# Mixer schedule reordered: Q projected before U, attention split into eight four-head calls with hi/lo keys in one tile and the sink as an extra score column, gating driven from U's evacuation

A Trainium2 kernel in Tile, reviewed for correctness before it was run.

## The reference

~~~python
import math
import jax, jax.numpy as jnp
from jax import lax
import numpy as np
D_MODEL = 1024
BATCH = 1
SEQ = 256
DEPTH = 2
D_FF = 2816
HEAD_DIM = 64
N_Q_HEADS = 16
N_KV_HEADS = 2
Q_PER_KV = N_Q_HEADS // N_KV_HEADS
ATTN_WIDTH = N_Q_HEADS * HEAD_DIM
KV_WIDTH = N_KV_HEADS * HEAD_DIM
WINDOW = 128
ATTN_BLOCK = 128
SGU_CHUNK = 128
SGU_GROUPS = 8
SGU_GROUP_CH = 128
SGU_WIDTH = SGU_GROUPS * SGU_GROUP_CH
IN_SPLIT_SIZES = (ATTN_WIDTH, KV_WIDTH, KV_WIDTH, SGU_WIDTH, SGU_WIDTH, D_MODEL, D_MODEL)
IN_WIDTH = sum(IN_SPLIT_SIZES)
IN_SPLIT_POINTS = tuple(int(p) for p in np.cumsum(IN_SPLIT_SIZES)[:-1])
RMS_EPS = 1e-6
LN_EPS = 1e-5
MASK_VALUE = -1e30
kernel_name = "hybrid_swa_sink_gmlp_macaron_sandwich"
def rms_norm(x, g):
    x32 = x.astype(jnp.float32)
    y = x32 * lax.rsqrt(jnp.mean(x32 * x32, axis=-1, keepdims=True) + RMS_EPS)
    return (y * g.astype(jnp.float32)).astype(x.dtype)
def layer_norm(x, g, b):
    x32 = x.astype(jnp.float32)
    mu = jnp.mean(x32, axis=-1, keepdims=True)
    xc = x32 - mu
    y = xc * lax.rsqrt(jnp.mean(xc * xc, axis=-1, keepdims=True) + LN_EPS)
    return (y * g.astype(jnp.float32) + b.astype(jnp.float32)).astype(x.dtype)
def swiglu(x, w1, w2):
    g, u = jnp.split(x @ w1, 2, axis=-1)
    return (jax.nn.silu(g) * u) @ w2
def sliding_window_attention(q, k, v, sinks):
    B, S, _ = q.shape
    nb = S // ATTN_BLOCK
    qb = q.reshape(B, nb, ATTN_BLOCK, N_KV_HEADS, Q_PER_KV, HEAD_DIM).astype(jnp.float32)
    kb = k.reshape(B, nb, ATTN_BLOCK, N_KV_HEADS, HEAD_DIM)
    vb = v.reshape(B, nb, ATTN_BLOCK, N_KV_HEADS, HEAD_DIM)
    kpad = jnp.zeros_like(kb[:, :1])
    vpad = jnp.zeros_like(vb[:, :1])
    k2 = jnp.concatenate([jnp.concatenate([kpad, kb[:, :-1]], axis=1), kb], axis=2).astype(jnp.float32)
    v2 = jnp.concatenate([jnp.concatenate([vpad, vb[:, :-1]], axis=1), vb], axis=2).astype(jnp.float32)
    scale = 1.0 / math.sqrt(HEAD_DIM)
    scores = jnp.einsum('bnqgrd,bnkgd->bngrqk', qb, k2) * scale
    qi = jnp.arange(ATTN_BLOCK)[:, None]
    kj = jnp.arange(2 * ATTN_BLOCK)[None, :]
    rel = qi + ATTN_BLOCK - kj
    band = (rel >= 0) & (rel < WINDOW)
    blk = jnp.arange(nb)[:, None, None]
    valid = band[None] & ((blk > 0) | (kj[None] >= ATTN_BLOCK))
    scores = jnp.where(valid[None, :, None, None], scores, MASK_VALUE)
    sink = sinks.astype(jnp.float32).reshape(1, 1, N_KV_HEADS, Q_PER_KV, 1)
    m = jnp.maximum(scores.max(axis=-1), sink)
    p = jnp.exp(scores - m[..., None])
    probs = p / (p.sum(axis=-1) + jnp.exp(sink - m))[..., None]
    out = jnp.einsum('bngrqk,bnkgd->bnqgrd', probs, v2)
    return out.reshape(B, S, ATTN_WIDTH).astype(q.dtype)
def spatial_gating(u, v, ln_g, ln_b, w_s, b_s):
    B, S, _ = u.shape
    nc = S // SGU_CHUNK
    vn = layer_norm(v, ln_g, ln_b).reshape(B, nc, SGU_CHUNK, SGU_GROUPS, SGU_GROUP_CH)
    causal = jnp.tril(jnp.ones((SGU_CHUNK, SGU_CHUNK), dtype=bool))
    w = jnp.where(causal[None], w_s, jnp.zeros_like(w_s))
    s = jnp.einsum('gts,bnsgc->bntgc', w, vn) + b_s.T[None, None, :, :, None]
    return u * s.reshape(B, S, SGU_WIDTH)
def setup_inputs(seed: int = 0) -> dict:
    key = jax.random.key(seed)
    ks = iter(jax.random.split(key, 32))
    f32 = jnp.float32
    def nrm(shape, fan_in, scale=1.0):
        return jax.random.normal(next(ks), shape, f32) * (scale * fan_in ** -0.5)
    def gain(shape):
        return 1.0 + 0.05 * jax.random.normal(next(ks), shape, f32)
    L, D = DEPTH, D_MODEL
    return {
        "x": jax.random.normal(next(ks), (BATCH, SEQ, D), f32),
        "ffn1_pre_g": gain((L, D)),
        "ffn1_w1": nrm((L, D, 2 * D_FF), D),
        "ffn1_w2": nrm((L, D_FF, D), D_FF),
        "ffn1_post_g": gain((L, D)),
        "mix_pre_g": gain((L, D)),
        "w_in": nrm((L, D, IN_WIDTH), D),
        "attn_sinks": 0.5 * jax.random.normal(next(ks), (L, N_Q_HEADS), f32),
        "sgu_ln_g": gain((L, SGU_WIDTH)),
        "sgu_ln_b": 0.02 * jax.random.normal(next(ks), (L, SGU_WIDTH), f32),
        "sgu_w": nrm((L, SGU_GROUPS, SGU_CHUNK, SGU_CHUNK), SGU_CHUNK, 0.5),
        "sgu_b": gain((L, SGU_GROUPS, SGU_CHUNK)),
        "w_attn_branch": nrm((L, ATTN_WIDTH, D), ATTN_WIDTH),
        "w_sgu_branch": nrm((L, SGU_WIDTH, D), SGU_WIDTH),
        "w_out": nrm((L, D, D), D),
        "mix_post_g": gain((L, D)),
        "ffn2_pre_g": gain((L, D)),
        "ffn2_w1": nrm((L, D, 2 * D_FF), D),
        "ffn2_w2": nrm((L, D_FF, D), D_FF),
        "ffn2_post_g": gain((L, D)),
    }
def reference(x, ffn1_pre_g, ffn1_w1, ffn1_w2, ffn1_post_g, mix_pre_g, w_in, attn_sinks,
              sgu_ln_g, sgu_ln_b, sgu_w, sgu_b, w_attn_branch, w_sgu_branch, w_out, mix_post_g,
              ffn2_pre_g, ffn2_w1, ffn2_w2, ffn2_post_g):
    for l in range(DEPTH):
        h = rms_norm(x, ffn1_pre_g[l])
        x = x + 0.5 * rms_norm(swiglu(h, ffn1_w1[l], ffn1_w2[l]), ffn1_post_g[l])
        h = rms_norm(x, mix_pre_g[l])
        z = h @ w_in[l]
        q, k, v, u_s, v_s, g_a, g_b = jnp.split(z, IN_SPLIT_POINTS, axis=-1)
        y_attn = sliding_window_attention(q, k, v, attn_sinks[l])
        y_sgu = spatial_gating(jax.nn.gelu(u_s, approximate=False), jax.nn.gelu(v_s, approximate=False),
                               sgu_ln_g[l], sgu_ln_b[l], sgu_w[l], sgu_b[l])
        merged = (jax.nn.sigmoid(g_a) * (y_attn @ w_attn_branch[l])
                  + jax.nn.sigmoid(g_b) * (y_sgu @ w_sgu_branch[l]))
        x = x + rms_norm(merged @ w_out[l], mix_post_g[l])
        h = rms_norm(x, ffn2_pre_g[l])
        x = x + 0.5 * rms_norm(swiglu(h, ffn2_w1[l], ffn2_w2[l]), ffn2_post_g[l])
    return x
_drawn_inputs = setup_inputs
def setup_inputs(seed=0):
    import zlib
    import numpy as np
    out = dict(_drawn_inputs(seed))
    spreads = {}
    factors = {'attn_sinks': 4.665, 'sgu_ln_g': 3.855, 'sgu_ln_b': 8.0}
    for name, (base, spread) in spreads.items():
        noise = np.random.default_rng([zlib.crc32(name.encode()), seed]).standard_normal(out[name].shape)
        drawn = base * np.exp(spread * noise) if base else spread * noise
        out[name] = __import__('jax').numpy.asarray(drawn.astype(out[name].dtype))
    for name, factor in factors.items():
        out[name] = (out[name] * factor).astype(out[name].dtype)
    return out
~~~

## The kernel before

This version passed the check below.

Parts that the change does not touch are left out, as marked.

~~~python
from contextlib import ExitStack
import concourse.bass as bass
import concourse.tile as tile
from concourse import mybir
from concourse._compat import with_exitstack
from concourse.masks import make_identity
F32 = mybir.dt.float32
F32R = mybir.dt.float32r
I32 = mybir.dt.int32
AF = mybir.ActivationFunctionType
ALU = mybir.AluOpType
PSUM = bass.MemoryType.PSUM
P = 128
D = 1024
KD = D // P
S = 256
NT = S // P
F = 2816
FC = F // P
FA = 4
DEPTH = 2
NH = 16
NKV = 2
HD = 64
G = 8
RMS_EPS = 1e-6
LN_EPS = 1e-5
MASK = -1e30
RING = 9
RAW = 4
STAG = 4
AHEAD = 7
HOLD = 4
LEAD = (9, 7, 5, 2)
LEAD_MIX = (6, 5, 4, 3)
AMONG = {1: "m8", 3: "n8"}
TURN = 1
TURN1 = 1
WARM = (11, 6)
ATTEND = (27, 32, 38, 44, 50, 56)
GATING = (9, 10, 11, 12)
GATE = (31, 33)
@with_exitstack
def trunk(ctx: ExitStack, tc: tile.TileContext, a: dict, out: bass.AP):
    nc = tc.nc
    def pool(name, bufs, **kw):
        return ctx.enter_context(tc.tile_pool(name=name, bufs=bufs, **kw))
    const = pool("const", 1)
    rawp = pool("raw", RAW)
    ring = pool("ring", RING)
    xtp = pool("xt", 1)
    m8 = pool("m8", 6)
    n8 = pool("n8", 2)
    t4 = pool("t4", 2)
    t2 = pool("t2", 6)
    kvp = pool("kv", 1)
    gp = pool("gp", 2)
    lay = pool("lay", 1)
    tiny = pool("tiny", 4)
    tiny2 = pool("tiny2", 2)
    mm = pool("mm", 8, space=PSUM)
    ctx.enter_context(tc.manual_schedule())
    ids = [0]
    def new(p, shape, tag, dt=F32, **kw):
        ids[0] += 1
        return p.tile(shape, dt, tag=tag, name=f"{tag}_{ids[0]}", **kw)
# ... lines 67 to 70 left out
    class Stream:
        def __init__(self):
            self.src, self.where = [], []
            self.raw, self.split = {}, {}
            self.loaded = self.ready = 0
            self.free = RING
            self.rest = None
            self.slip = False
            self.gain = {}
        def add(self, src, where="ring"):
            self.src.append(src)
            self.where.append(where)
            return len(self.src) - 1
        def load(self, n):
            while self.loaded < min(n, len(self.src)):
                u = self.loaded
                self.raw[u] = new(rawp, [P, 1024], "raw")
                nc.sync.dma_start(self.raw[u], self.src[u])
                self.loaded += 1
        def first(self):
            self.raw[0] = new(rawp, [P, 1024], "raw")
            both = new(m8, [P, 2, 1024], "m8", F32R)
            self.split[0] = both[:, 0, :], both[:, 1, :]
            self.loaded = self.ready = 1
            for b in halves():
                nc.sync.dma_start(self.raw[0][:, b], self.src[0][:, b])
                yield
            for i in range(2):
                self.high(0, (i,))
                yield
                self.lower(0, (i,))
                yield
            del self.raw[0]
            self.load(1 + RAW)
        def high(self, u, which=(0, 1)):
            h = self.split[u][0]
            if u not in self.gain:
                nc.scalar.copy(h, self.raw[u])
                return
            for i in which:
                b = halves()[i]
                nc.scalar.activation(h[:, b], self.raw[u][:, b], AF.Copy, scale=self.gain[u][i])
        def lower(self, u, which=(0, 1)):
            h, lo = self.split[u]
            if u not in self.gain:
                nc.vector.tensor_tensor(out=lo, in0=self.raw[u], in1=f(h), op=ALU.subtract)
                return
            for i in which:
                b = halves()[i]
                nc.vector.scalar_tensor_tensor(out=lo[:, b], in0=self.raw[u][:, b], scalar=self.gain[u][i],
                                               in1=f(h[:, b]), op0=ALU.mult, op1=ALU.subtract)
        def upto(self, n, spare=0):
            while self.ready < min(n, len(self.src)):
                u = self.ready
                if self.where[u] == "ring":
# ... lines 126 to 129 left out
                if self.where[u] == "ring":
                    h, lo = new(ring, [P, 1024], "wh", F32R), new(ring, [P, 1024], "wl", F32R)
                else:
                    at = self.where[u]
                    both = new({"m8": m8, "n8": n8}[at], [P, 2, 1024], at, F32R)
                    h, lo = both[:, 0, :], both[:, 1, :]
                self.split[u] = (h, lo)
                self.high(u)
                self.ready += 1
                self.low()
                self.rest = u
                if not self.slip:
                    self.low()
        def low(self):
            if self.rest is not None:
                u = self.rest
                self.rest = None
# ... lines 147 to 149 left out
        def __getitem__(self, u):
            self.upto(u + 1)
            if self.rest == u:
                self.low()
            return self.split[u]
        def done(self, u):
            self.free += self.where[u] == "ring"
    st = Stream()
    def split(h, lo, src):
        nc.scalar.copy(h, src)
        nc.vector.tensor_tensor(out=lo, in0=src, in1=f(h), op=ALU.subtract)
    def halves():
        return [slice(h * 512, (h + 1) * 512) for h in range(2)]
    def square(parts, h, src):
        junk = new(t2, [P, 512], "t2")
        nc.scalar.activation(junk, src, AF.Square, accum_out=parts[:, h:h + 1])
    def rsqrt(sums):
        ys, ws = [], []
        for v, k in sums:
            y = new(tiny, [P, 1], "ry")
            nc.vector.tensor_scalar(out=y.bitcast(I32), in0=v.bitcast(I32), scalar1=-0.5,
                                    scalar2=float(0x5F3759DF + (k << 23)), op0=ALU.mult, op1=ALU.add)
            ys.append(y)
        for v, k in sums:
            w = new(tiny, [P, 1], "rw")
            nc.vector.tensor_scalar(out=w, in0=v, scalar1=-0.5 / 4.0 ** k, scalar2=None, op0=ALU.mult)
            ws.append(w)
        for _ in range(3):
            ts = []
            for y, w in zip(ys, ws):
                t = new(tiny, [P, 1], "rt")
                nc.vector.scalar_tensor_tensor(out=t, in0=y, scalar=w, in1=y, op0=ALU.mult, op1=ALU.mult)
                ts.append(t)
            for i, t in enumerate(ts):
                y = new(tiny, [P, 1], "ry")
                nc.vector.scalar_tensor_tensor(out=y, in0=t, scalar=1.5, in1=ys[i], op0=ALU.add, op1=ALU.mult)
                ys[i] = y
        return ys
    def total(parts):
        v = new(tiny, [P, 1], "rv")
        nc.vector.scalar_tensor_tensor(out=v, in0=parts[:, 0:1], scalar=D * RMS_EPS, in1=parts[:, 1:2],
                                       op0=ALU.add, op1=ALU.add)
        return v
    def bank():
        return new(mm, [P, 512], "mm")
    def transpose4(src, c0):
# ... lines 196 to 232 left out
    def row_major(o, u, m, ah, al):
# ... lines 234 to 239 left out
        st.done(u)
    def feature_pairs(os, us, both):
        wide = [[(o, st[u][0], flat(both[:, k]), k) for k in range(KD)] for o, u in zip(os, us)]
        narrow = [(o[:, 0:S], st[u][1], both[:, k, 0, :], k) for o, u in zip(os, us) for k in range(KD)]
# ... lines 244 to 249 left out
    class FirstFFN:
# ... lines 251 to 255 left out
        def begin(self, t):
            self.o[t] = [bank(), bank()]
        def steps(self, t, xth, xtl):
            def one(half, k, which=(0, 1, 2)):
                h, lo = st[self.units[half * 4 + k // 2]]
                ws = slice(k % 2 * 512, (k % 2 + 1) * 512)
# ... lines 262 to 289 left out
    class FirstMix:
# ... lines 291 to 294 left out
        def begin(self, t):
            self.o[t] = [bank(), bank()]
        def steps(self, t, xth, xtl):
            def one(k, which):
                h, lo = st[self.units[k]]
# ... lines 300 to 359 left out
    def project(units, lhs, k_post, gpost, gpre, nxt, xt, behind=None):
# ... lines 361 to 393 left out
        def weigh_x(t, h):
            b = halves()[h]
            nc.vector.tensor_tensor(out=og[t][:, b], in0=xs[t][:, b], in1=gpre[:, b], op=ALU.mult)
        def scale(t, r):
            for b in halves():
                nc.vector.tensor_scalar(out=og[t][:, b], in0=og[t][:, b], scalar1=r, scalar2=None, op0=ALU.mult)
# ... lines 400 to 410 left out
        if nxt is None:
# ... lines 412 to 415 left out
            r, = rsqrt([(total(parts[0]), k_post)])
            for h, b in enumerate(halves()):
                add(0, h, r)
                nc.sync.dma_start(out[rows_of(0), b], xs[0][:, b])
            head(1)
            k = 0.25 ** k_post
            vb = new(tiny, [P, 1], "rv")
            nc.vector.tensor_scalar(out=vb, in0=parts[1][:, 0:1], scalar1=D * RMS_EPS, scalar2=k, op0=ALU.add,
                                    op1=ALU.mult)
            vw = new(tiny, [P, 1], "rw")
            nc.vector.tensor_scalar(out=vw, in0=vb, scalar1=-0.5, scalar2=None, op0=ALU.mult)
            weigh_o(1, 1)
            root = new(tiny, [P, 1], "rb")
            nc.scalar.activation(root, parts[1][:, 1:2], AF.Sqrt, bias=vb, scale=k)
            w = new(tiny, [P, 1], "rw")
            nc.vector.scalar_tensor_tensor(out=w, in0=parts[1][:, 1:2], scalar=-0.5 * k, in1=vw, op0=ALU.mult,
                                           op1=ALU.add)
            r = new(tiny, [P, 1], "ry")
            nc.vector.reciprocal(r, root)
            for _ in range(2):
                v = new(tiny, [P, 1], "rt")
# ... lines 437 to 444 left out
            return None
        xth, xtl = xt
        first = nxt.first
        def turn(t, h):
            return transpose4(og[t], h * 4)
        def quarter(t, h):
            return og[t].rearrange("p (a b) -> p a b", a=KD)[:, h * 4:h * 4 + 4, :]
        def high(t, h, ps, pieces=1):
            n = 4 // pieces
            for k in range(0, 4, n):
                nc.scalar.copy(xth[:, h * 4 + k:h * 4 + k + n, rows_of(t)], ps[:, k:k + n, :])
        def low(t, h, ps):
            at = (slice(None), slice(h * 4, h * 4 + 4), rows_of(t))
            nc.vector.tensor_tensor(out=xtl[at], in0=ps, in1=f(xth[at]), op=ALU.subtract)
        head(0)
        r, = rsqrt([(total(parts[0]), k_post)])
        add(0, 0, r)
        weigh_x(0, 0)
        weigh_o(0, 1)
        add(0, 1, r)
        weigh_x(0, 1)
        ps = [None, None]
        def turn00():
            ps[0] = turn(0, 0)
            high(0, 0, ps[0], 2)
        head(1, turn00)
        low(0, 0, ps[0])
        first.begin(0)
        hi, lo, rest = first.steps(0, xth, xtl)[:3]
        for i, s in enumerate(hi):
            if i == TURN1:
                ps[1] = turn(0, 1)
                high(0, 1, ps[1])
            s()
        for s in lo:
            s()
        r1, = rsqrt([(total(parts[1]), k_post)])
        low(0, 1, ps[1])
        nsq = [new(tiny2, [P, 2], "nsq") for _ in range(NT)]
        for h, b in enumerate(halves()):
            square(nsq[0], h, xs[0][:, b])
        add(1, 0, r1)
# ... lines 487 to 493 left out
        dg = diagonal([r0])
        scale(1, rn)
        st.upto(fence)
        st.low()
        for i, s in enumerate(rest):
            if i == first.late:
                turned = [turn(1, h) for h in range(2)]
# ... lines 501 to 504 left out
                for h in range(2):
                    nc.vector.tensor_tensor(out=quarter(0, h), in0=ps[h], in1=bc4(rb[:, 0, :]), op=ALU.mult)
            s()
        nxt.prepare()
        turn0 = first.finish(0, r0, nxt.into)
        first.begin(1)
        hi, lo, rest = first.steps(1, xth, xtl)[:3]
        for i, s in enumerate(hi + lo):
            s()
            if i % 2 == 0:
                st.upto(min(st.ready + 1, first.units[-1] + 1 + AHEAD))
        for i, s in enumerate(rest):
            if i == 0:
                for h in range(2):
# ... lines 519 to 527 left out
    class FFN:
# ... lines 529 to 539 left out
        def lhs(self, c):
            return self.into[c // 8][0][:, c % 8, :], self.into[c // 8][1][:, c % 8, :]
        def middle(self, xt, xth, xtl, turn1, early):
            for _ in range(2):
                self.into.append((new(m8, [P, 8, S], "m8", F32R), new(m8, [P, 8, S], "m8", F32R)))
            for c in range(FA, FC):
                o = [bank(), bank()]
                us = self.cols[(c - FA) * 2:(c - FA) * 2 + 2]
                feature_pairs(o, us, xt)
                if c == FA + 2:
                    turn1()
                s = new(t2, [P, 512], "t2")
                y = s.rearrange("p (a b) -> p a b", a=2)
                for half in range(2):
                    nc.scalar.copy(y[:, half, :], o[half][:, S:2 * S])
                    nc.vector.tensor_tensor(out=y[:, half, :], in0=o[half][:, 0:S], in1=y[:, half, :], op=ALU.add)
                    if half == 0:
                        nc.scalar.activation(y[:, 0, :], y[:, 0, :], AF.Silu)
                nc.vector.tensor_tensor(out=y[:, 1, :], in0=y[:, 0, :], in1=y[:, 1, :], op=ALU.mult)
                st.upto(us[1] + 1 + AHEAD)
                hh, hl = self.lhs(c)
                split(hh, hl, s[:, S:2 * S])
                if c == FA + 2:
                    early()
    class Mix:
        def __init__(self, l):
            self.l = l
            w = a["w_in"][l]
            self.first = FirstMix(l)
            self.u = [st.add(w[18 + j]) for j in range(KD)]
            self.q = [st.add(w[10 + j]) for j in range(KD)]
            self.gb = [st.add(w[34 + j]) for j in range(KD)]
            self.sg = [st.add(a["w_sgu_branch"][l, j]) for j in range(KD)]
            self.ga = [st.add(w[26 + j]) for j in range(KD)]
            self.at = [st.add(a["w_attn_branch"][l, j]) for j in range(KD)]
            self.rows, self.among = [], []
            for j in range(KD):
                self.rows.append(st.add(a["w_out"][l, j]))
                if j in AMONG:
                    self.among.append(st.add(a["ffn2_w1"][l, len(self.among)], AMONG[j]))
            self.into = None
            self.pre, self.post, self.k_post = "mix_pre_g", "mix_post_g", 5
        def tables(self):
            l = self.l
            self.wt = new(lay, [P, G, P], "wt")
            nc.sync.dma_start(self.wt, a["sgu_w"][:, l])
            nc.gpsimd.affine_select(out=self.wt, in_=self.wt, compare_op=ALU.is_ge, fill=0.0, base=0,
                                    pattern=[[0, G], [1, P]], channel_multiplier=-1)
            self.sb = new(lay, [P, G, P], "sb")
            nc.sync.dma_start(self.sb, a["sgu_b"][l:l + 1].partition_broadcast(P))
        def prepare(self):
            vs = new(n8, [P, NT, D], "n8")
            vv = new(kvp, [P, NT, NKV, 2, HD], "vv", F32R)
            kth = new(kvp, [P, NKV, S], "kth", F32R)
            self.into = (vs, vv, kth, ktl, gain("sgu_ln_g", self.l), gain("sgu_ln_b", self.l))
        def lhs(self, c):
            return self.mh[:, c, :], self.ml[:, c, :]
        def gating(self, g):
            vs = self.into[0]
            ps = bank().rearrange("p (a b c) -> p a b c", a=2, b=NT)
            for i in range(2):
                for n in range(NT):
                    nc.tensor.matmul(ps[:, i, n, :], vs[:, n, (g + i) * P:(g + i + 1) * P], self.wt[:, g + i, :],
                                     start=True, stop=True)
            yield 1
            y = new(t2, [P, 2, NT, P], "t2")
            nc.vector.tensor_tensor(out=y, in0=ps, in1=self.sb[:, g:g + 2, :].unsqueeze(2).to_broadcast([P, 2, NT, P]),
                                    op=ALU.add)
            yf = y.rearrange("p a n t -> p a (n t)")
            nc.vector.tensor_tensor(out=yf, in0=yf, in1=self.ut[:, g:g + 2, :], op=ALU.mult)
            yield 1
            nc.scalar.copy(self.ysh[:, g:g + 2, :], yf)
            yield 1
            nc.vector.tensor_tensor(out=self.ysl[:, g:g + 2, :], in0=yf, in1=f(self.ysh[:, g:g + 2, :]),
                                    op=ALU.subtract)
        def attend(self, g, n, heads):
            _, vv, kth, ktl = self.into[:4]
            l, qs_, yah, yal = self.l, self.qs, self.yah, self.yal
            nh = len(heads)
            order = heads[0::2] + heads[1::2]
            nk = (n + 1) * P
            qs = rows_of(n)
            half = nh // 2
            s = [bank().rearrange("p (a b) -> p a b", a=half) for _ in range(2)]
            for i in range(half):
                for r in range(2):
                    q_ = qs_[r][:, heads[0] // 2 + i, qs]
                    nc.tensor.matmul(s[r][:, i, :], q_, kth[:, g, 0:nk], start=True, stop=False)
                    nc.tensor.matmul(s[r][:, i, :], q_, ktl[r][:, g, 0:nk], start=False, stop=True)
            yield 3
            m = new(tiny2, [P, 8], "m")
            p = new(t4, [P, nh, nk], "t4")
            mk = mask.rearrange("p a b -> p (a b)")[:, 256 - nk:]
            for i, hd in enumerate(order):
                nc.vector.tensor_tensor_reduce(out=p[:, i, :], in0=s[i // half][:, i % half, :], in1=mk, scale=1.0,
                                               scalar=sinks[:, l, hd:hd + 1], op0=ALU.add, op1=ALU.max,
                                               accum_out=m[:, i:i + 1])
            nm = new(tiny2, [P, 8], "nm")
            nc.vector.tensor_scalar(out=nm[:, :nh], in0=m[:, :nh], scalar1=-1.0, scalar2=None, op0=ALU.mult)
            sk = new(tiny2, [P, 8], "sk")
            nc.vector.tensor_tensor(
                out=sk[:, :nh].rearrange("p (r j) -> p r j", r=2),
                in0=sinks[:, l, heads[0]:heads[0] + nh].rearrange("p (j r) -> p r j", r=2),
                in1=nm[:, :nh].rearrange("p (r j) -> p r j", r=2), op=ALU.add)
            yield 1
            sm = new(tiny2, [P, 8], "sm")
            for i in range(nh):
                nc.scalar.activation(p[:, i, :], p[:, i, :], AF.Exp, bias=nm[:, i:i + 1],
                                     accum_out=sm[:, i:i + 1])
            nc.scalar.activation(sk[:, :nh], sk[:, :nh], AF.Exp)
            yield 3
            dn = new(tiny2, [P, 8], "dn")
            nc.vector.tensor_tensor(out=dn[:, :nh], in0=sm[:, :nh], in1=sk[:, :nh], op=ALU.add)
            rd = new(tiny2, [P, 8], "rd")
            nc.vector.reciprocal(rd[:, :nh], dn[:, :nh])
            nc.gpsimd.tensor_tensor(out=p, in0=p, in1=rd[:, :nh].unsqueeze(2).to_broadcast([P, nh, nk]),
                                    op=ALU.mult)
            yield 4
            parts = []
            for i0 in range(0, nh, 4):
                for c in range(n + 1):
                    ps = bank()
                    for i, hd in enumerate(range(i0, i0 + 4)):
                        nc.tensor.transpose(ps[:, i * P:(i + 1) * P], p[:, hd, c * P:(c + 1) * P], ident)
                    ph, pl = new(t2, [P, 512], "t2", F32R), new(t2, [P, 512], "t2", F32R)
                    split(ph, pl, ps)
                    parts.append((i0, c, ph, pl))
            yield 5
            outs = []
            for i0, c, ph, pl in parts:
                if c == 0:
                    o = bank()
                    outs.append((i0, o.rearrange("p (a b) -> p a b", a=4)))
                v = vv[:, c, g].rearrange("p r d -> p (r d)")
                nc.tensor.matmul(o, v, ph, start=(c == 0), stop=False)
                nc.tensor.matmul(o, v, pl, start=False, stop=(c == n))
            yield 2
            y0, y = [new(t2, [P, half, P], "t2") for _ in range(2)]
            sides = []
            for r in range(2):
                i0, o = outs[r % len(outs)]
                at = r * half - i0
                sides.append((slice(r * HD, (r + 1) * HD), slice((1 - r) * HD, (2 - r) * HD), o[:, at:at + half, :]))
            for own, other, o in sides:
                nc.scalar.copy(y0[own], o[other])
            yield 1
            for own, other, o in sides:
                nc.vector.tensor_tensor(out=y[own], in0=o[own], in1=y0[own], op=ALU.add)
            yield 1
            js = slice(heads[0] // 2, heads[0] // 2 + half)
            nc.scalar.copy(yah[:, js, qs], y)
            yield 1
            nc.vector.tensor_tensor(out=yal[:, js, qs], in0=y, in1=f(yah[:, js, qs]), op=ALU.subtract)
        def middle(self, xt, xth, xtl, turn1, early):
            todo = {}
            now = [0]
            def at(slot, fn):
                todo.setdefault(slot, []).append(fn)
            def go(gen, half):
                wait = next(gen, None)
                if wait is not None:
                    at(divmod(half + wait, 2), lambda: go(gen, half + wait))
            def beside(product):
                for fn in todo.pop((now[0], 0), ()):
                    fn()
                u = product()
                for fn in todo.pop((now[0], 1), ()):
                    fn()
                if u in self.at:
                    st.upto(self.rows[-1] + 1, 1)
                else:
                    st.upto(u + 1 + AHEAD)
                now[0] += 1
            def pairs(units, ah, al, evac):
                for j in range(KD):
                    def product():
                        if j % 2 == 0:
                            o[:] = [bank().rearrange("p (a b) -> p a b", a=2)]
                        feature_major(o[0][:, j % 2, :], units[j], ah, al)
                        return units[j]
# ... lines 720 to 722 left out
                    if j % 2:
                        half = 2 * now[0] + 1
                        at(divmod(half, 2), lambda j=j, o=o[0], half=half: go(evac(j - 1, o), half))
            def quads(units, ah, al, evac):
                for j in range(KD):
                    def product():
                        if j % 4 == 0:
                            o[:] = [bank() for _ in range(NT)]
                        row_major(o, units[j], j % 4, ah, al)
                        return units[j]
                    if j % 4 == 0:
                        o = [None] * NT
                    beside(product)
                    if j % 4 == 3:
                        for t in range(NT):
                            half = 2 * now[0] + t
                            at(divmod(half, 2), lambda h=j // 4, t=t, o=o[t], half=half: go(evac(h, t, o), half))
            self.ut = new(n8, [P, G, S], "n8")
            at((3, 0), lambda: go(turn1(), 6))
            at((20, 0), early)
            self.ysh, self.ysl = new(m8, [P, G, S], "m8", F32R), new(m8, [P, G, S], "m8", F32R)
            for i, slot in enumerate(GATING):
                at((slot, 0), lambda i=i, slot=slot: go(self.gating(2 * i), 2 * slot))
            def to(dst, j, o, func=AF.Copy):
                nc.scalar.activation(dst[:, j:j + 2, :], o, func)
                yield from ()
            pairs(self.u, xth, xtl, lambda j, o: to(self.ut, j, o, AF.Gelu))
            self.qs = new(m8, [P, KD, S], "m8", F32R), new(m8, [P, KD, S], "m8", F32R)
            self.yah, self.yal = new(m8, [P, KD, S], "m8", F32R), new(m8, [P, KD, S], "m8", F32R)
            def evac_q(j, o):
                js = slice(j, j + 2)
                own = [(self.qs[r], slice(r * HD, (r + 1) * HD), slice((1 - r) * HD, (2 - r) * HD)) for r in range(2)]
                for q, b, _ in own:
                    nc.scalar.mul(q[b, js, :], o[b], 0.125)
                yield 1
                for q, b, other in own:
                    nc.vector.scalar_tensor_tensor(out=q[other, js, :], in0=o[b], scalar=0.125,
                                                   in1=f(q[b, js, :]), op0=ALU.mult, op1=ALU.subtract)
            calls = []
            for g in range(NKV):
                h0 = g * 8
                calls.append((g, 0, list(range(h0, h0 + 8))))
                for i0 in range(0, 8, 4):
                    calls.append((g, 1, list(range(h0 + i0, h0 + i0 + 4))))
            for half, call in zip(ATTEND, calls):
                at(divmod(half, 2), lambda half=half, call=call: go(self.attend(*call), half))
            pairs(self.q, xth, xtl, evac_q)
            def rows_to(dst, h, t, o):
                nc.scalar.copy(dst[:, t, halves()[h]], o)
                yield from ()
            gb = new(n8, [P, NT, D], "n8")
            quads(self.gb, xth, xtl, lambda h, t, o: rows_to(gb, h, t, o))
            so = new(n8, [P, NT, D], "n8")
            def gate_b(h):
                b = halves()[h]
                nc.scalar.activation(gb[:, :, b], gb[:, :, b], AF.Sigmoid)
                yield 2
                for t in range(NT):
                    nc.gpsimd.tensor_tensor(out=so[:, t, b], in0=so[:, t, b], in1=gb[:, t, b], op=ALU.mult)
            for h, slot in enumerate(GATE):
                at((slot, 0), lambda h=h, slot=slot: go(gate_b(h), 2 * slot))
            quads(self.sg, self.ysh, self.ysl, lambda h, t, o: rows_to(so, h, t, o))
            ga = new(m8, [P, NT, D], "m8")
            def gate_a(h, t, o):
                nc.scalar.activation(ga[:, t, halves()[h]], o, AF.Sigmoid)
                yield from ()
            quads(self.ga, xth, xtl, gate_a)
            self.mh, self.ml = new(m8, [P, KD, S], "m8", F32R), new(m8, [P, KD, S], "m8", F32R)
            def merge(h, t, o):
                b = halves()[h]
                y = new(t2, [P, 512], "t2")
                nc.vector.tensor_tensor(out=y, in0=o, in1=ga[:, t, b], op=ALU.mult)
                nc.gpsimd.tensor_tensor(out=y, in0=y, in1=so[:, t, b], op=ALU.add)
                yield 4
                at_ = (slice(None), slice(h * 4, h * 4 + 4), rows_of(t))
                ps = transpose4(y, 0)
                nc.scalar.copy(self.mh[at_], ps)
                yield 1
                nc.vector.tensor_tensor(out=self.ml[at_], in0=ps, in1=f(self.mh[at_]), op=ALU.subtract)
            quads(self.at, self.yah, self.yal, merge)
            def behind(c, part):
                for fn in todo.pop((now[0] + c, part), ()):
                    fn()
            return behind
    subs = []
    for l in range(DEPTH):
        subs += [FFN(l, 1), Mix(l)]
        subs.append(FFN(l, 2, subs[-1].among))
    ident = new(const, [P, P], "ident")
    make_identity(nc, ident)
    xs = [new(const, [P, D], f"x{t}") for t in range(NT)]
    g0 = new(const, [P, KD], "g0")
    nc.scalar.dma_start(g0, a["gain0"])
    def load_x(t, h):
        nc.sync.dma_start(xs[t][:, halves()[h]], a["x"][rows_of(t), halves()[h]])
    load_x(0, 0)
    begin = st.first()
    next(begin)
    load_x(1, 0)
    next(begin)
    st.load(2)
    load_x(0, 1)
    load_x(1, 1)
    st.load(RAW)
    for u in (0, 1, 4, 5):
        st.gain[u] = [g0[:, k:k + 1] for k in (u % 4 * 2, u % 4 * 2 + 1)]
    sinks = new(const, [P, DEPTH, NH], "sinks")
    ones = new(const, [P, P], "ones")
    nc.gpsimd.memset(ones, 1.0)
    mask = new(const, [P, 2, P], "mask")
    nc.gpsimd.memset(mask, 0.0)
    nc.gpsimd.affine_select(out=mask[:, 0, :], in_=mask[:, 0, :], compare_op=ALU.is_gt, fill=MASK,
                            base=0, pattern=[[1, P]], channel_multiplier=-1)
    nc.gpsimd.affine_select(out=mask[:, 1, :], in_=mask[:, 1, :], compare_op=ALU.is_ge, fill=MASK,
                            base=0, pattern=[[-1, P]], channel_multiplier=1)
    ktl = [new(const, [P, NKV, S], f"ktl{r}", F32R) for r in range(2)]
    for k in ktl:
        nc.gpsimd.memset(f(k), 0.0)
    first = subs[0].first
    xu = new(n8, [P, KD, S], "n8", F32R), new(n8, [P, KD, S], "n8", F32R)
    xg = [new(t4, [P, KD, P], "t4") for _ in range(NT)]
    def quarter0(t, h):
        return slice(None), slice(h * 4, h * 4 + 4), rows_of(t)
    def high0(x, t, h, src):
        nc.scalar.copy(x[0][quarter0(t, h)], src)
    def low0(x, t, h, src):
        nc.vector.tensor_tensor(out=x[1][quarter0(t, h)], in0=src, in1=f(x[0][quarter0(t, h)]), op=ALU.subtract)
    one = []
    for t in range(NT):
        first.begin(t)
        one.append(first.steps(t, *xu)[3])
    def some(u, t, which):
        for k, i in which:
            one[t](u // 4, u % 4 * 2 + k, (i,))
    SOON, LATE = ((0, 0), (0, 2), (1, 0)), ((0, 1), (1, 1), (1, 2))
    def units(u):
        for which in (SOON, LATE):
            for t in range(NT):
                some(u, t, which)
    def warm(n):
        for _ in range(n):
            nc.tensor.transpose(cold[:, 0:P], ident, ident)
    cold = bank()
    table = new(tiny, [P, 1], "rt")
    nc.scalar.activation(table, ident[:, 0:1], AF.Copy)
    warm(WARM[0])
    turned, src0 = {}, {}
    parts = [new(tiny2, [P, 2], "parts") for _ in range(NT)]
    def turn0(t, h):
        turned[t, h] = src0[t, h] = transpose4(xs[t], h * 4)
    def square0(t, h):
        square(parts[t], h, xs[t][:, halves()[h]])
    def high1(t, h):
        high0(xu, t, h, src0[t, h])
# ... lines 877 to 893 left out
    some(0, 1, ((0, 0), (0, 1), (0, 2)))
    for t in range(NT):
        some(0, t, ((1, 0), (1, 2)))
    some(0, 0, ((1, 1),))
    some(0, 1, ((1, 1),))
    st.upto(2)
    for t in range(NT):
        turn0(t, 1)
    src0[0, 1] = xg[0][:, 4:8, :]
    for i in range(4):
        nc.scalar.activation(xg[0][:, 4 + i, :], turned[0, 1][:, i, :], AF.Copy, scale=g0[:, 4 + i:5 + i])
    src0[1, 1] = xg[1][:, 4:8, :]
    nc.vector.tensor_tensor(out=xg[1][:, 4:8, :], in0=turned[1, 1],
                            in1=g0[:, 4:8].unsqueeze(2).to_broadcast([P, 4, P]), op=ALU.mult)
    for t in range(NT):
        high1(t, 1)
        low1(t, 1)
# ... lines 911 to 918 left out
    st.upto(6)
    r01 = rsqrt([(total(p), 5) for p in parts])
    dg = diagonal(r01)
    units(4)
# ... lines 923 to 927 left out
    def norm(t, h):
        if h == 0:
            for k in range(4):
                nc.vector.scalar_tensor_tensor(out=xg[t][:, k, :], in0=turned[t, h][:, k, :], scalar=g0[:, k:k + 1],
                                               in1=rb[:, t, :], op0=ALU.mult, op1=ALU.mult)
        else:
            nc.vector.tensor_tensor(out=xg[t][:, 4:8, :], in0=xg[t][:, 4:8, :], in1=bc4(rb[:, t, :]), op=ALU.mult)
        high0(xt, t, h, xg[t][:, h * 4:h * 4 + 4, :])
# ... lines 936 to 939 left out
    normed(0, 0)
    st.slip = True
    st.upto(9)
    norm(1, 0)
# ... lines 944 to 950 left out
    subs[0].prepare()
    turns = [first.finish(t, r01[t], subs[0].into) for t in range(NT)]
    def turn1():
        for turn in turns:
            turn()
    for i, sub in enumerate(subs):
        last = i == len(subs) - 1
        nxt = None if last else subs[i + 1]
        gains = []
        def early():
            gains.append(gain(sub.post, i // 3))
            if not last:
                gains.append(gain(nxt.pre, (i + 1) // 3))
            if i == 0:
                nc.sync.dma_start(sinks, a["attn_sinks"].unsqueeze(0).partition_broadcast(P))
            if isinstance(nxt, Mix):
                nxt.tables()
        behind = sub.middle(both, *xt, turn1, early)
        turn1 = project(sub.rows, sub.lhs, sub.k_post, gains[0], None if last else gains[1], nxt, xt, behind)
def kernel(**inputs):
    import numpy as np
    import concourse.bacc as bacc
    from concourse.bass_utils import run_bass_kernel_spmd
    L = DEPTH
    src = {k: np.asarray(v) for k, v in inputs.items()}
# ... lines 976 to 1010 left out
    args = {n[3:]: nc.dram_tensor(n, x.shape, F32, kind="ExternalInput").ap() for n, x in arrays.items()}
    out = nc.dram_tensor("out", (S, D), F32, kind="ExternalOutput").ap()
# ... lines 1013 to 1017 left out
~~~

## The change

The mixer projects Q before U, so attention can start seven slots in and spread over eight equal four-head calls. For the first token block, the high and low key parts sit side by side in one tile. One 256-column matmul then replaces two 128-column ones, and VectorE adds the halves with the mask. The sink becomes one extra score column, so the exponential's accumulator gives the whole denominator. GELU and spatial gating follow U's evacuation directly, and the gate and branch buffers are created only when first needed.

~~~diff
--- before.py
+++ after.py
@@ -36,10 +36,11 @@
 AMONG = {1: "m8", 3: "n8"}
 TURN = 1
 TURN1 = 1
 WARM = (11, 6)
-ATTEND = (27, 32, 38, 44, 50, 56)
-GATING = (9, 10, 11, 12)
+ATTEND = (14, 20, 26, 32, 38, 44, 50, 56)
+GELU = 1
+GATING = 1
 GATE = (31, 33)
 @with_exitstack
 def trunk(ctx: ExitStack, tc: tile.TileContext, a: dict, out: bass.AP):
     nc = tc.nc
@@ -565,10 +566,10 @@
         def __init__(self, l):
             self.l = l
             w = a["w_in"][l]
             self.first = FirstMix(l)
+            self.q = [st.add(w[10 + j]) for j in range(KD)]
             self.u = [st.add(w[18 + j]) for j in range(KD)]
-            self.q = [st.add(w[10 + j]) for j in range(KD)]
             self.gb = [st.add(w[34 + j]) for j in range(KD)]
             self.sg = [st.add(a["w_sgu_branch"][l, j]) for j in range(KD)]
             self.ga = [st.add(w[26 + j]) for j in range(KD)]
             self.at = [st.add(a["w_attn_branch"][l, j]) for j in range(KD)]
@@ -589,9 +590,8 @@
             nc.sync.dma_start(self.sb, a["sgu_b"][l:l + 1].partition_broadcast(P))
         def prepare(self):
             vs = new(n8, [P, NT, D], "n8")
             vv = new(kvp, [P, NT, NKV, 2, HD], "vv", F32R)
-            kth = new(kvp, [P, NKV, S], "kth", F32R)
             self.into = (vs, vv, kth, ktl, gain("sgu_ln_g", self.l), gain("sgu_ln_b", self.l))
         def lhs(self, c):
             return self.mh[:, c, :], self.ml[:, c, :]
         def gating(self, g):
@@ -614,80 +614,74 @@
                                     op=ALU.subtract)
         def attend(self, g, n, heads):
             _, vv, kth, ktl = self.into[:4]
             l, qs_, yah, yal = self.l, self.qs, self.yah, self.yal
-            nh = len(heads)
             order = heads[0::2] + heads[1::2]
             nk = (n + 1) * P
             qs = rows_of(n)
-            half = nh // 2
-            s = [bank().rearrange("p (a b) -> p a b", a=half) for _ in range(2)]
-            for i in range(half):
+            s = [bank().rearrange("p (a b) -> p a b", a=2) for _ in range(2)]
+            for i in range(2):
                 for r in range(2):
                     q_ = qs_[r][:, heads[0] // 2 + i, qs]
-                    nc.tensor.matmul(s[r][:, i, :], q_, kth[:, g, 0:nk], start=True, stop=False)
-                    nc.tensor.matmul(s[r][:, i, :], q_, ktl[r][:, g, 0:nk], start=False, stop=True)
+                    if n == 0:
+                        nc.tensor.matmul(s[r][:, i, :], q_, keys[:, r:r + 2, g, 0:nk], start=True, stop=True)
+                    else:
+                        nc.tensor.matmul(s[r][:, i, :], q_, kth[:, g, 0:nk], start=True, stop=False)
+                        nc.tensor.matmul(s[r][:, i, :], q_, ktl[r][:, g, 0:nk], start=False, stop=True)
             yield 3
-            m = new(tiny2, [P, 8], "m")
-            p = new(t4, [P, nh, nk], "t4")
-            mk = mask.rearrange("p a b -> p (a b)")[:, 256 - nk:]
+            m = new(tiny2, [P, 4], "m")
+            p = new(t4, [P, 4, nk + 1], "t4")
+            if n == 0:
+                for r in range(2):
+                    nc.vector.tensor_tensor(out=p[:, 2 * r:2 * r + 2, 0:nk], in0=s[r][:, :, 0:nk],
+                                            in1=mask[:, 1:2, :].to_broadcast([P, 2, P]), op=ALU.add)
             for i, hd in enumerate(order):
-                nc.vector.tensor_tensor_reduce(out=p[:, i, :], in0=s[i // half][:, i % half, :], in1=mk, scale=1.0,
-                                               scalar=sinks[:, l, hd:hd + 1], op0=ALU.add, op1=ALU.max,
+                part = s[i // 2][:, i % 2, :]
+                nc.vector.tensor_tensor_reduce(out=p[:, i, 0:nk], in0=part[:, P:2 * P] if n == 0 else part,
+                                               in1=p[:, i, 0:nk] if n == 0 else mask.rearrange("p a b -> p (a b)"),
+                                               scale=1.0, scalar=sinks[:, l, hd:hd + 1], op0=ALU.add, op1=ALU.max,
                                                accum_out=m[:, i:i + 1])
-            nm = new(tiny2, [P, 8], "nm")
-            nc.vector.tensor_scalar(out=nm[:, :nh], in0=m[:, :nh], scalar1=-1.0, scalar2=None, op0=ALU.mult)
-            sk = new(tiny2, [P, 8], "sk")
-            nc.vector.tensor_tensor(
-                out=sk[:, :nh].rearrange("p (r j) -> p r j", r=2),
-                in0=sinks[:, l, heads[0]:heads[0] + nh].rearrange("p (j r) -> p r j", r=2),
-                in1=nm[:, :nh].rearrange("p (r j) -> p r j", r=2), op=ALU.add)
+            nm = new(tiny2, [P, 4], "nm")
+            nc.vector.tensor_scalar(out=nm, in0=m, scalar1=-1.0, scalar2=None, op0=ALU.mult)
+            nc.scalar.copy(p[:, :, nk:nk + 1].rearrange("p (r j) a -> p r (j a)", r=2),
+                           sinks[:, l, heads[0]:heads[0] + 4].rearrange("p (j r) -> p r j", r=2))
             yield 1
-            sm = new(tiny2, [P, 8], "sm")
-            for i in range(nh):
+            sm = new(tiny2, [P, 4], "sm")
+            for i in range(4):
                 nc.scalar.activation(p[:, i, :], p[:, i, :], AF.Exp, bias=nm[:, i:i + 1],
                                      accum_out=sm[:, i:i + 1])
-            nc.scalar.activation(sk[:, :nh], sk[:, :nh], AF.Exp)
             yield 3
-            dn = new(tiny2, [P, 8], "dn")
-            nc.vector.tensor_tensor(out=dn[:, :nh], in0=sm[:, :nh], in1=sk[:, :nh], op=ALU.add)
-            rd = new(tiny2, [P, 8], "rd")
-            nc.vector.reciprocal(rd[:, :nh], dn[:, :nh])
-            nc.gpsimd.tensor_tensor(out=p, in0=p, in1=rd[:, :nh].unsqueeze(2).to_broadcast([P, nh, nk]),
-                                    op=ALU.mult)
+            rd = new(tiny2, [P, 4], "rd")
+            nc.vector.reciprocal(rd, sm)
+            nc.vector.tensor_tensor(out=p[:, :, 0:nk], in0=p[:, :, 0:nk],
+                                    in1=rd.unsqueeze(2).to_broadcast([P, 4, nk]), op=ALU.mult)
             yield 4
             parts = []
-            for i0 in range(0, nh, 4):
-                for c in range(n + 1):
-                    ps = bank()
-                    for i, hd in enumerate(range(i0, i0 + 4)):
-                        nc.tensor.transpose(ps[:, i * P:(i + 1) * P], p[:, hd, c * P:(c + 1) * P], ident)
-                    ph, pl = new(t2, [P, 512], "t2", F32R), new(t2, [P, 512], "t2", F32R)
-                    split(ph, pl, ps)
-                    parts.append((i0, c, ph, pl))
+            for c in range(n + 1):
+                ps = bank()
+                for i in range(4):
+                    nc.tensor.transpose(ps[:, i * P:(i + 1) * P], p[:, i, c * P:(c + 1) * P], ident)
+                ph, pl = new(t2, [P, 512], "t2", F32R), new(t2, [P, 512], "t2", F32R)
+                split(ph, pl, ps)
+                parts.append((c, ph, pl))
             yield 5
-            outs = []
-            for i0, c, ph, pl in parts:
-                if c == 0:
-                    o = bank()
-                    outs.append((i0, o.rearrange("p (a b) -> p a b", a=4)))
+            o = bank()
+            for c, ph, pl in parts:
                 v = vv[:, c, g].rearrange("p r d -> p (r d)")
                 nc.tensor.matmul(o, v, ph, start=(c == 0), stop=False)
                 nc.tensor.matmul(o, v, pl, start=False, stop=(c == n))
+            o = o.rearrange("p (a b) -> p a b", a=4)
             yield 2
-            y0, y = [new(t2, [P, half, P], "t2") for _ in range(2)]
-            sides = []
-            for r in range(2):
-                i0, o = outs[r % len(outs)]
-                at = r * half - i0
-                sides.append((slice(r * HD, (r + 1) * HD), slice((1 - r) * HD, (2 - r) * HD), o[:, at:at + half, :]))
+            y0, y = [new(t2, [P, 2, P], "t2") for _ in range(2)]
+            sides = [(slice(r * HD, (r + 1) * HD), slice((1 - r) * HD, (2 - r) * HD), o[:, 2 * r:2 * r + 2, :])
+                     for r in range(2)]
             for own, other, o in sides:
                 nc.scalar.copy(y0[own], o[other])
             yield 1
             for own, other, o in sides:
                 nc.vector.tensor_tensor(out=y[own], in0=o[own], in1=y0[own], op=ALU.add)
             yield 1
-            js = slice(heads[0] // 2, heads[0] // 2 + half)
+            js = slice(heads[0] // 2, heads[0] // 2 + 2)
             nc.scalar.copy(yah[:, js, qs], y)
             yield 1
             nc.vector.tensor_tensor(out=yal[:, js, qs], in0=y, in1=f(yah[:, js, qs]), op=ALU.subtract)
         def middle(self, xt, xth, xtl, turn1, early):
@@ -740,14 +734,8 @@
             self.ut = new(n8, [P, G, S], "n8")
             at((3, 0), lambda: go(turn1(), 6))
             at((20, 0), early)
             self.ysh, self.ysl = new(m8, [P, G, S], "m8", F32R), new(m8, [P, G, S], "m8", F32R)
-            for i, slot in enumerate(GATING):
-                at((slot, 0), lambda i=i, slot=slot: go(self.gating(2 * i), 2 * slot))
-            def to(dst, j, o, func=AF.Copy):
-                nc.scalar.activation(dst[:, j:j + 2, :], o, func)
-                yield from ()
-            pairs(self.u, xth, xtl, lambda j, o: to(self.ut, j, o, AF.Gelu))
             self.qs = new(m8, [P, KD, S], "m8", F32R), new(m8, [P, KD, S], "m8", F32R)
             self.yah, self.yal = new(m8, [P, KD, S], "m8", F32R), new(m8, [P, KD, S], "m8", F32R)
             def evac_q(j, o):
                 js = slice(j, j + 2)
@@ -757,32 +745,41 @@
                 yield 1
                 for q, b, other in own:
                     nc.vector.scalar_tensor_tensor(out=q[other, js, :], in0=o[b], scalar=0.125,
                                                    in1=f(q[b, js, :]), op0=ALU.mult, op1=ALU.subtract)
-            calls = []
-            for g in range(NKV):
-                h0 = g * 8
-                calls.append((g, 0, list(range(h0, h0 + 8))))
-                for i0 in range(0, 8, 4):
-                    calls.append((g, 1, list(range(h0 + i0, h0 + i0 + 4))))
+            calls = [(g, n, list(range(h, h + 4))) for g in range(NKV) for n in range(NT)
+                     for h in range(g * 8, g * 8 + 8, 4)]
             for half, call in zip(ATTEND, calls):
                 at(divmod(half, 2), lambda half=half, call=call: go(self.attend(*call), half))
             pairs(self.q, xth, xtl, evac_q)
+            def evac_u(j, o):
+                nc.scalar.copy(self.ut[:, j:j + 2, :], o)
+                if j % 4 == 2:
+                    us = slice(j - 2, j + 2)
+                    yield GELU
+                    nc.scalar.activation(self.ut[:, us, :], self.ut[:, us, :], AF.Gelu)
+                    for g in (j - 2, j):
+                        yield GATING
+                        yield from self.gating(g)
+            pairs(self.u, xth, xtl, evac_u)
             def rows_to(dst, h, t, o):
                 nc.scalar.copy(dst[:, t, halves()[h]], o)
                 yield from ()
-            gb = new(n8, [P, NT, D], "n8")
-            quads(self.gb, xth, xtl, lambda h, t, o: rows_to(gb, h, t, o))
-            so = new(n8, [P, NT, D], "n8")
+            rows_ = {}
+            def place(name):
+                if name not in rows_:
+                    rows_[name] = new(n8, [P, NT, D], "n8")
+                return rows_[name]
+            quads(self.gb, xth, xtl, lambda h, t, o: rows_to(place("gb"), h, t, o))
             def gate_b(h):
-                b = halves()[h]
+                b, gb, so = halves()[h], place("gb"), place("so")
                 nc.scalar.activation(gb[:, :, b], gb[:, :, b], AF.Sigmoid)
                 yield 2
                 for t in range(NT):
                     nc.gpsimd.tensor_tensor(out=so[:, t, b], in0=so[:, t, b], in1=gb[:, t, b], op=ALU.mult)
             for h, slot in enumerate(GATE):
                 at((slot, 0), lambda h=h, slot=slot: go(gate_b(h), 2 * slot))
-            quads(self.sg, self.ysh, self.ysl, lambda h, t, o: rows_to(so, h, t, o))
+            quads(self.sg, self.ysh, self.ysl, lambda h, t, o: rows_to(place("so"), h, t, o))
             ga = new(m8, [P, NT, D], "m8")
             def gate_a(h, t, o):
                 nc.scalar.activation(ga[:, t, halves()[h]], o, AF.Sigmoid)
                 yield from ()
@@ -791,9 +788,9 @@
             def merge(h, t, o):
                 b = halves()[h]
                 y = new(t2, [P, 512], "t2")
                 nc.vector.tensor_tensor(out=y, in0=o, in1=ga[:, t, b], op=ALU.mult)
-                nc.gpsimd.tensor_tensor(out=y, in0=y, in1=so[:, t, b], op=ALU.add)
+                nc.gpsimd.tensor_tensor(out=y, in0=y, in1=place("so")[:, t, b], op=ALU.add)
                 yield 4
                 at_ = (slice(None), slice(h * 4, h * 4 + 4), rows_of(t))
                 ps = transpose4(y, 0)
                 nc.scalar.copy(self.mh[at_], ps)
@@ -834,9 +831,10 @@
     nc.gpsimd.affine_select(out=mask[:, 0, :], in_=mask[:, 0, :], compare_op=ALU.is_gt, fill=MASK,
                             base=0, pattern=[[1, P]], channel_multiplier=-1)
     nc.gpsimd.affine_select(out=mask[:, 1, :], in_=mask[:, 1, :], compare_op=ALU.is_ge, fill=MASK,
                             base=0, pattern=[[-1, P]], channel_multiplier=1)
-    ktl = [new(const, [P, NKV, S], f"ktl{r}", F32R) for r in range(2)]
+    keys = new(const, [P, 3, NKV, S], "keys", F32R)
+    kth, ktl = keys[:, 1], (keys[:, 0], keys[:, 2])
     for k in ktl:
         nc.gpsimd.memset(f(k), 0.0)
     first = subs[0].first
     xu = new(n8, [P, KD, S], "n8", F32R), new(n8, [P, KD, S], "n8", F32R)
~~~

## The check

The check is the build for the chip, then a run in the instruction-level simulator with its race detector on. The run must end, and the outputs must be finite and agree with the reference within bounds. The ways it can end:

A. it passes
B. a data race: two accesses to the same memory (SBUF, PSUM or DRAM) that nothing orders, a PSUM bank conflict among them
C. a semaphore race: a wait that different increments can meet, or an increment or clear that is not ordered with a wait and can change what the wait sees
D. deadlock or hang: instructions wait on each other for ever, whether the build finds the cycle, the simulator stops, or the run times out
E. NaN or inf turns up in an output or on the way
F. wrong values: finite, but they differ from the reference by more than the check allows
G. a read of memory that was never written or still holds another tile's data, or an access out of bounds
H. the build refuses the kernel: no space, an operand or instruction that the hardware rules do not allow, or a check of the builder such as low-precision accumulation
I. the chip stops the program with an error

## The review, before the run

Time below is counted in halves, twice the slot number plus the part. Products run Q in slots 0–7, U 8–15, gb 16–23, sg 24–31, ga 32–39 and at 40–47.

**Keys.** `keys[:, r:r + 2, g, 0:nk]` is (ktl0, kth) for r=0 and (kth, ktl1) for r=1. Either sum is the high plus low product. Each matmul fills 256 columns of a 512-column bank with `start=True, stop=True`. The second `start` clears flags, not data (the Trainium skill, PSUM page), and nothing accumulates across it. Moving `kth` to a constant tile keeps tracked dependencies, and `ktl` already lived there.

**Mask and maximum, n=0.** The first add reads PSUM and the SBUF mask. The reduce reads PSUM columns 128–255 and SBUF `p`. Neither takes two PSUM inputs. `mask[:, 1:2, :]` is the causal half, as before. For n=1 the full mask matches nk=256.

**Sink.** Column nk is written by `nc.scalar.copy` in the order (h0, h2, h1, h3), which matches `order`. The Exp covers nk+1 written columns, so `sm` equals the old `sm + sk`. Normalisation and transposes use only `0:nk`. The output halves `o[:, 2 * r:2 * r + 2, :]` match that order.

**Q readiness.** Pairs finish at 6, 10, 14 and 18. The calls at 14 and 20 need pairs 0–1 and 2–3 of the heads, and g=1 starts at 38. All are ready.

**K and V of block 1.** `turn1` starts at 6, and its first reader is now the call at 26, formerly 32. Its body is not shown. The old gating already read both blocks of `vs` at 18, so it should be done.

**Gating.** U evacuates at 21, 25, 29 and 33, with GELU at 26 and 34. Gating matmuls run at 27, 31, 35 and 39, and the last `ysl` is at 42, before sg at slot 24. Every wait is at least 1, so no entry lands in a list already popped.

**n8, 2 slots.** `vs` is last read at 39. `ut` is last read at 40, queued ahead of gb's first evacuation at 40. `so` starts at 56. This fits.

**m8, 6 slots.** qs, ysh/ysl and yah/yal make six. qs is free after 56, ga starts at 72, and mh/ml start at 92. This fits.

**t4, 2 slots.** Each `p` lives from H+3 to H+11, and calls are 6 apart. At most two are live.

**t2, 6 slots.** This is the tightest count. At 38 the third call's four `ph`/`pl` tiles, gating's `y` and the second call's `y0` make six. At 39 `y` comes in after gating's `y` had its last read, again six. At 40 and 41 it is 4+1+1. At 45, 63 and 69 it is 4+2. Slots are taken at the first write, so creating `y0` and `y` together does not make seven.

**PSUM, 8 banks.** The peaks are six. At 33 these are one U, two scores, two gb and one output. At 39 they are two scores, one output, one gating and two gb. At 56.5 they are two scores, one output and three sg.

**Small tags.** m, nm, sm and rd have two slots each and live at most three halves.

**SBUF.** `keys` adds 2 KiB to the constants, and `kth` leaves the kv pool. `p` grows by 16 bytes per slot before padding, while `sk` and `dn` disappear. That is about neutral.

**Cross-engine use of `p`.** The ACT write of the sink column is disjoint from VectorE's writes. ACT has already copied the transposes that read the slot's previous tile.

**Late readers.** The last `yal` is written at 77, before the at products at 80.5. gate_b ends at 68 and merge starts at 88.

**Least trusted.** Two builder questions remain. `p[:, :, nk:nk + 1].rearrange("p (r j) a -> p r (j a)", r=2)` merges a stride of nk+1 with a size-1 dimension, which is legal only if unit dimensions are ignored. The n=0 matmul pairs a `[P, 256]` output with a `[P, 2, 128]` moving operand, whereas other wide products use `flat`. Both are sound as access patterns. The exactly full t2 comes next.

Chances: A 70, B 3, C 1, D 7, E 1, F 4, G 4, H 9, I 1.

Forecast: A

## The result

The version passed the check. It also gave the right result on a Trainium2 chip.

## Which parts matter

Each of these was run through the same check:

- the change without its part at lines 593 to 618 (from `kth = new(kvp, [P, NKV, S], "kth", F32R)`) of the kernel before: was refused by the build ("ValueError: Not enough space for pool "lay" with 8 kb per partition, max_allocated=0 in MemoryType.SB. There was 7.375 kb per partition left /   Pool allocated at kernel.py:48 /   line 1014, in kernel: trunk(tc, args, out)")

## Why

The one part-left-out run decides a question of space. That run puts back `kth = new(kvp, [P, NKV, S], "kth", F32R)` (and the unused `nh`) beside the new `keys = new(const, [P, 3, NKV, S], "keys", F32R)`. The extra tile is 2·256·4 bytes = 2 KiB per partition.

The build then refuses pool "lay", which needs 8 kb (`wt` and `sb`, 4 KiB each) with 7.375 kb left. By subtraction, the passing version has about 9.375 kb at that point, so about 1.375 kb remains after `lay`, for `tiny` and `tiny2` if pools are placed in the order the code makes them. The change fits because `keys` takes the place of `ktl` (4 KiB) and `kth` (2 KiB) and does not sit beside them.

Had space been found, that variant would still have been wrong by reading: `self.into` would pass the separate `kth`, and `keys[:, 1]` would not be what `finish` fills. This was not run past the build.

**Key halves.** `keys[:, r:r + 2, g, 0:nk]` is (low, high) for r=0 and (high, low) for r=1. The two column halves are added by VectorE, so their order does not matter. With `start=True, stop=True` nothing accumulates across the two products in a bank. The later matmul's start clears flags and not data, as the Trainium skill's PSUM page states.

**Sink.** The copy into column `nk` uses `p (j r) -> p r j`, which gives the same head order as `heads[0::2] + heads[1::2]`. The maximum is seeded with the sink, so no exponent is positive, and the Exp over the `nk + 1` columns, the sink's included, gives `sm` the full denominator. Normalising and transposing only `0:nk` keeps the extra column out of the V product. A copy in plain head order would give finite, wrong probabilities (not run).

**Deferred steps.** `go` files the next step at `half + wait`. `yield GELU` and `yield GATING` are 1, so each lands in a list not yet popped. A zero would file the step under a key already popped, so the gating tail would never be issued and the sg product would read unwritten `ysh`/`ysl` (not run).

**t2 slots.** At half 38 the call from 26 holds four tiles, gating's `y` one and the call from 20 its `y0`. That is six of six. At 39 gating's `y` has had its last read before the call's `y` is first written. With `GATING = 2` that last read moves to 39 and the count could touch seven (not run).

**n8 slots.** `vs` is last read at 39. `ut` is last read at 40, by a step filed during half 39, before gb's evacuation is filed for half 40. So `gb` finds a slot, and `so` first writes at 56.

**Build legality.** The merge `(j a)` over a unit dimension and the `[P, 2, 128]` moving operand against a 256-column output were both accepted.

The evidence does not settle whether the lazy `place` was needed, nor how much room the waits and `ATTEND` spacing have. The bodies behind `turn1` and `finish` are not printed, so the order of block 1's keys and values before the call at half 26 rests on the passing run.

## On a chip

The result states that this version also gave the right result on a Trainium2 chip, so the main question a simulator pass leaves open is answered for that run. The Trainium skill's PSUM page says the hardware does not arbitrate two engines on one bank and quadrant, so the guard there rests on the tracked dependencies; nothing shown tests other timings or inputs.

## The review in hindsight

The forecast was right. What decided it was counting the schedule in halves and putting a number on the tags that turn over in the mixer: six of six in t2, two of two in n8, six of eight banks. The step "ACT write of the sink column is disjoint from VectorE's writes" and the check of the head order closed the new softmax path.

One weakness is real. The review called SBUF space "about neutral", which is correct as a difference, but it did not look at how much was left. It spent its builder doubts on the `(j a)` rearrange and the operand shape, both of which the build accepted. The part-left-out run shows that 2 KiB more per partition is already refused. Adding up every pool was not possible with lines left out, but moving `kth` into `keys` could have been named as a step on which the fit might depend.

## What to carry to other kernels

When a tile is folded into a larger one, make sure the old allocation goes in the same change: here keeping a 2 KiB tile beside its replacement was refused, and the error named a later pool that had not changed. Compare the added and removed bytes per partition, and also ask how much was left. When deferred work is moved to other slots, recount each small pool's live tiles step by step, since a passing version can sit exactly at its limit.
